# A change to a kernel

A Trainium2 kernel in Tile for eight cores. Each change is traced through the code before it is run; then its result is given, and at the end why.

## The inputs

From the reference program:

~~~python
D_MODEL = 1024
BATCH = 1
SEQ = 512
DEPTH = 2
GRID_W = 64
CTX_LEN = 256
N_MIXERS = 2
N_A_LAYERS = (DEPTH + N_MIXERS - 1) // N_MIXERS
N_B_LAYERS = DEPTH // N_MIXERS
DN_ALPHA = (2.0 * DEPTH) ** 0.25
DN_BETA = (8.0 * DEPTH) ** -0.25
LN_EPS = 1e-5
CHUNK = 128
ROWS_PER_CHUNK = CHUNK // GRID_W
A_WIDTH = D_MODEL
A_HEADS = 8
A_GROUP = A_WIDTH // A_HEADS
GLA_HEADS = 4
GLA_DK = D_MODEL // 2 // GLA_HEADS
GLA_DV = D_MODEL // GLA_HEADS
GLA_QK = GLA_HEADS * GLA_DK
GLA_V = GLA_HEADS * GLA_DV
GLA_GATE_RANK = 16
GLA_TAU = 16.0
GLA_CHUNK = 64
GLA_IN = 2 * GLA_QK + 2 * GLA_V + 2 * GLA_GATE_RANK
PEER_HEADS = 8
PEER_NKEYS = 128
PEER_EXPERTS = PEER_NKEYS * PEER_NKEYS
PEER_QDIM = 128
PEER_HALF = PEER_QDIM // 2
PEER_TOPK = 16
PEER_BLOCK = 128
kernel_name = "hybrid_chunkmlp_gla_peer_prefix_dit"
_drawn_inputs = setup_float32
def setup_float32(seed: int = 0) -> dict:
    key = jax.random.key(0)
    ks = jax.random.split(key, 24)
    f32 = jnp.float32
    def nrm(k, shape, s):
        return jax.random.normal(k, shape, f32) * s
    d = D_MODEL
    return {
        "x": nrm(ks[0], (BATCH, SEQ, d), 1.0),
        "c": nrm(ks[1], (BATCH, d), 1.0),
        "ctx": nrm(ks[2], (BATCH, CTX_LEN, d), 1.0),
        "c_ctx": nrm(ks[3], (d,), 1.0),
        "w_mod": nrm(ks[4], (DEPTH, d, 6 * d), 0.5 * d ** -0.5),
        "b_mod": nrm(ks[5], (DEPTH, 6 * d), 0.01),
        "ln_g": 1.0 + nrm(ks[6], (DEPTH, 2, d), 0.01),
        "ln_b": nrm(ks[7], (DEPTH, 2, d), 0.01),
        "a_w_in": nrm(ks[8], (N_A_LAYERS, d, 2 * A_WIDTH), d ** -0.5),
        "a_norm_g": 1.0 + nrm(ks[9], (N_A_LAYERS, A_WIDTH), 0.01),
        "a_norm_b": nrm(ks[10], (N_A_LAYERS, A_WIDTH), 0.01),
        "a_w_s": nrm(ks[11], (N_A_LAYERS, A_HEADS, CHUNK, CHUNK), CHUNK ** -0.5),
        "a_b_s": 1.0 + nrm(ks[12], (N_A_LAYERS, A_HEADS, CHUNK), 0.01),
        "a_w_out": nrm(ks[13], (N_A_LAYERS, A_WIDTH, d), DN_BETA * A_WIDTH ** -0.5),
        "b_w_in": nrm(ks[14], (N_B_LAYERS, d, GLA_IN), d ** -0.5),
        "b_w_gate": nrm(ks[15], (N_B_LAYERS, 2, GLA_GATE_RANK, GLA_QK), GLA_GATE_RANK ** -0.5),
        "b_gate_bias": nrm(ks[16], (N_B_LAYERS, 2, GLA_QK), 0.01),
        "b_gn_g": 1.0 + nrm(ks[17], (N_B_LAYERS, GLA_V), 0.01),
        "b_w_out": nrm(ks[18], (N_B_LAYERS, GLA_V, d), DN_BETA * GLA_V ** -0.5),
        "p_w_q": nrm(ks[19], (DEPTH, d, PEER_HEADS * PEER_QDIM), d ** -0.5),
        "p_keys": nrm(ks[20], (DEPTH, 2, PEER_NKEYS, PEER_HALF), PEER_HALF ** -0.5),
        "p_u": nrm(ks[21], (DEPTH, PEER_EXPERTS, d), d ** -0.5),
        "p_v": nrm(ks[22], (DEPTH, PEER_EXPERTS, d), DN_BETA),
    }
def setup_float32(seed=0):
    import zlib
    import numpy as np
    out = dict(_drawn_inputs(seed))
    spreads = {}
    factors = {'ctx': 6.189,
     'c_ctx': 8.0,
     'b_mod': 4.544,
     'a_norm_g': 37.309,
     'a_norm_b': 40.541,
     'a_b_s': 42.475,
     'b_w_gate': 3.952,
     'b_gate_bias': 8.0,
     'b_gn_g': 64.0}
    for name, (base, spread) in spreads.items():
        noise = np.random.default_rng([zlib.crc32(name.encode()), seed]).standard_normal(out[name].shape)
        drawn = base * np.exp(spread * noise) if base else spread * noise
        out[name] = __import__('jax').numpy.asarray(drawn.astype(out[name].dtype))
    for name, factor in factors.items():
        out[name] = (out[name] * factor).astype(out[name].dtype)
    return out
def setup_inputs():
    return {k: jnp.asarray(v).astype(jnp.bfloat16) for k, v in setup_float32(0).items()}
~~~

## The kernel

This version passes the check below. Parts that the changes do not touch are left out, as marked.

~~~python
import math
from concourse import mybir, bass
AF = mybir.ActivationFunctionType
OP = mybir.AluOpType
BF = mybir.dt.bfloat16
F32 = mybir.dt.float32
I32 = mybir.dt.int32
U16 = mybir.dt.uint16
GROUPS = [list(range(8))]
ALPHA = 4.0 ** 0.25
EPS = 1e-5
ALL8 = ("core_a", "core_b", "hbm")
NEG = -3.0e38
LAST = ((0, 512), (512, 768), (768, 1024))
def input_shard_spec():
    return {
                "w_mod": (None, None, ALL8),
        "b_mod": (None, ALL8),
        "a_norm_g": (None, ALL8),
        "a_norm_b": (None, ALL8),
        "a_w_s": (None, ALL8, None, None),
        "a_b_s": (None, ALL8, None),
        "b_gn_g": (None, ALL8),
        "p_u": (None, ALL8, None),
        "p_v": (None, ALL8, None),
    }
class K:
    def __init__(self, tc, ins, outs):
        self.tc, self.nc, self.ins, self.out = tc, tc.nc, ins, outs[0]
    def xchg(self, out, in_, stream=None, **kw):
        with self.tc.collective(replica_groups=GROUPS, shared_outs=[out], sems=1, stream=stream) as cc:
            (recv,) = cc.sems
            inc = cc.remote_dma_broadcast_einops(out, in_, remote_sem=recv, **kw)
            cc.wait_inc(recv, inc, acquire=[out])
    def xreduce(self, out, in_, pattern, stream=None):
        with self.tc.collective(replica_groups=GROUPS, shared_outs=[out], shared_ins=[in_], sems=1, stream=stream) as cc:
            (recv,) = cc.sems
            inc = cc.remote_dma_broadcast_einops(out, in_, remote_sem=recv, reduce=pattern, op=OP.add)
            cc.wait_inc(recv, inc, acquire=[out], acquire_for_writing=[in_])
    def bk(self):
        return self.psb.tile([128, 512], F32, name="bk", tag="bk")
    def sm(self, dt=F32):
        return self.pss.tile([128, 512 if dt == F32 else 1024], dt, name="sm", tag="sm")
    def table(self, name):
        self.nc.scalar.preload_act_table_set(name)
    def after(self, dst, src):
        self.nc.gpsimd.tensor_copy(dst, src)
    def consts(self, tp):
        nc, cp = self.nc, self.cp
        ii = tp.tile([128, 128], I32, name="ii")
        nc.gpsimd.iota(ii[:], [[1, 128]], base=0, channel_multiplier=0)
        pi = cp.tile([128, 1], I32, name="pi")
        nc.gpsimd.iota(pi[:], [[0, 1]], base=0, channel_multiplier=1)
        iof = tp.tile([128, 128], F32, name="iof")
        nc.vector.tensor_copy(iof[:], ii[:])
        pf = cp.tile([128, 1], F32, name="pf")
        nc.vector.tensor_copy(pf[:], pi[:])
        self.idf = cp.tile([128, 128], F32, name="idf")
        nc.vector.tensor_scalar(self.idf[:], iof[:], pf[:], None, OP.is_equal)
        self.idb = cp.tile([128, 128], BF, name="idb")
        nc.vector.tensor_copy(self.idb[:], self.idf[:])
        yield
        self.ik = cp.tile([128, 2, 128], I32, name="ik")
        nc.vector.tensor_copy(self.ik[:], ii[:].unsqueeze(1).to_broadcast([128, 2, 128]))
        jc = tp.tile([128, 1], F32, name="jc")
        nc.vector.tensor_scalar(jc[:], pf[:], 64.0, None, OP.is_ge)
        same = tp.tile([128, 128], F32, name="same")
        nc.vector.tensor_scalar(same[:], iof[:], 64.0, jc[:], OP.is_ge, OP.is_equal)
        self.gmask = cp.tile([128, 2, 128], F32, name="gmask")
        nc.vector.tensor_scalar(self.gmask[:, 0, :], iof[:], pf[:], None, OP.is_ge)
        nc.vector.tensor_scalar(self.gmask[:, 1, :], iof[:], pf[:], None, OP.is_le)
        nc.vector.tensor_mul(self.gmask[:], self.gmask[:], same[:].unsqueeze(1).to_broadcast([128, 2, 128]))
        self.csel = cp.tile([128, 2], F32, name="csel")
        nc.vector.tensor_copy(self.csel[:, 1:2], jc[:])
        nc.vector.tensor_scalar(self.csel[:, 0:1], jc[:], -1.0, 1.0, OP.mult, OP.add)
        self.gmex = cp.tile([128, 2, 128], F32, name="gmex")
        nc.vector.tensor_tensor(self.gmex[:], same[:].unsqueeze(1).to_broadcast([128, 2, 128]), self.gmask[:], OP.subtract)
        self.io8 = cp.tile([128, 128, 8], BF, name="io8")
        nc.vector.tensor_copy(self.io8[:], ii[:].unsqueeze(2).to_broadcast([128, 128, 8]))
        self.ones = cp.tile([128, 128], BF, name="ones")
        nc.vector.memset(self.ones[:], 1.0)
        self.inv256 = cp.tile([128, 128], BF, name="inv256")
        nc.vector.memset(self.inv256[:], 1.0 / 256.0)
        self.epst = cp.tile([128, 1], F32, name="epst")
        nc.vector.memset(self.epst[:], EPS)
        par = cp.tile([4, 1], I32, name="par")
        nc.vector.tensor_scalar(par[:], pi[0:4, :], 1, None, OP.bitwise_and)
        self.sel = cp.tile([4, 2], BF, name="sel")
        nc.vector.tensor_copy(self.sel[:, 1:2], par[:])
        nc.vector.tensor_scalar(self.sel[:, 0:1], self.sel[:, 1:2], -1.0, 1.0, OP.mult, OP.add)
    def vector_load(self):
        nc, cp, ins = self.nc, self.cp, self.ins
        rows = cp.tile([28, 128], BF, name="crows")
        nc.sync.dma_start(out=rows[0:8, :], in_=ins["c"][:, :].rearrange("o (k p) -> (o k) p", p=128))
        nc.sync.dma_start(out=rows[8:16, :], in_=ins["c_ctx"][:].rearrange("(k p) -> k p", p=128))
        nc.sync.dma_start(out=rows[16:28, :], in_=ins["b_mod"][:, :].rearrange("l (i p) -> (l i) p", p=128))
        return rows
    def vectors(self, rows):
        nc, cp, ins = self.nc, self.cp, self.ins
        ps = self.sm(BF)
        nc.tensor.transpose(ps[:, 0:28], rows[:], self.idb[0:28, 0:28])
        self.bm = cp.tile([128, 12], F32, name="bm")
        nc.vector.tensor_copy(self.bm[:], ps[:, 16:28])
        sc = cp.tile([128, 8, 2], F32, name="sc")
        nc.scalar.activation(sc[:].rearrange("p k g -> p g k"), ps[:, 0:16].rearrange("p (g k) -> p g k", g=2), AF.Silu)
        self.sc4 = cp.tile([128, 8, 4], BF, name="sc4")
        nc.vector.tensor_copy(self.sc4[:, :, 0:2], sc[:])
        nc.vector.tensor_sub(self.sc4[:, :, 2:4], sc[:], self.sc4[:, :, 0:2])
    def vectors2_load(self):
        nc, cp, ins = self.nc, self.cp, self.ins
        rows = cp.tile([67, 128], BF, name="vrows")
        nc.sync.dma_start(out=rows[64:65, :], in_=ins["a_norm_g"][:, :])
        nc.sync.dma_start(out=rows[65:66, :], in_=ins["a_norm_b"][:, :])
        nc.sync.dma_start(out=rows[66:67, :], in_=ins["b_gn_g"][:, :])
        nc.sync.dma_start(out=rows[0:32, :], in_=ins["ln_g"][:, :, :].rearrange("l j (k p) -> (l j k) p", p=128))
        nc.sync.dma_start(out=rows[32:64, :], in_=ins["ln_b"][:, :, :].rearrange("l j (k p) -> (l j k) p", p=128))
        return rows
    def vectors2(self, rows):
        nc, cp = self.nc, self.cp
        ps = self.sm(BF)
        nc.tensor.transpose(ps[:, 0:67], rows[:], self.idb[0:67, 0:67])
        self.vc = cp.tile([128, 67], F32, name="vc")
        nc.vector.tensor_copy(self.vc[:], ps[:, 0:67])
        self.lng = lambda l, j: self.vc[:, (l * 2 + j) * 8:(l * 2 + j) * 8 + 8]
        self.lnb = lambda l, j: self.vc[:, 32 + (l * 2 + j) * 8:32 + (l * 2 + j) * 8 + 8]
    def mod_load(self, l, gate=None):
        wm = self.modp.tile([128, 8, 768], BF, name="wm", tag="wm", bufs=1)
        for k in range(0, 8, 4):
            if gate is not None:
                self.after(wm[0:1, k, 0:1], gate)
            self.nc.sync.dma_start(out=wm[:, k:k + 4, :], in_=self.ins["w_mod"][l, k * 128:(k + 4) * 128, :].rearrange("(k p) c -> p k c", p=128))
        return wm
    def mod_layer(self, l, wm):
        nc = self.nc
        pm = self.modp.tile([128, 6, 4], F32, name=f"pm{l}")
        for kh in range(2):
            ps = self.sm() if l == 0 else self.bk()
            for i in range(6):
                for k in range(4 * kh, 4 * kh + 4):
                    nc.tensor.matmul(ps[:, 4 * i:4 * i + 4], lhsT=wm[:, k, i * 128:(i + 1) * 128], rhs=self.sc4[:, k, :], start=k % 4 == 0, stop=k % 4 == 3)
            pv = ps[:, 0:24].rearrange("p (i g) -> p i g", g=4)
            if kh == 0:
                nc.vector.tensor_copy(pm[:], pv)
                nc.vector.tensor_add(pm[:, :, 0:2], pm[:, :, 0:2], self.bm[:, 6 * l:6 * l + 6].unsqueeze(2).to_broadcast([128, 6, 2]))
            else:
                nc.vector.tensor_add(pm[:], pm[:], pv)
        mo = self.modp.tile([128, 6, 2], F32, name=f"mo{l}")
        nc.vector.tensor_add(mo[:], pm[:, :, 0:2], pm[:, :, 2:4])
        self.mo = mo
        mr = self.cp.tile([128, 6, 8, 2], F32, name=f"mr{l}")
        self.xchg(mr[:].rearrange("p a k g -> p (a k g)").rearrange("p (r f) -> p r f", r=8), mo[:].rearrange("p i g -> p (i g)"), repeat="R p f -> S p R f")
        return mr
    def mod_row(self, col, spans, t):
        nc = self.nc
        cb = [self.rowp.tile([128, 8, 128], BF, name="cb", tag="cb", bufs=4) for _ in range(2 if t.dtype == F32 else 1)]
        for g, a, b in spans:
            src = col[:, :, g:g + 1].to_broadcast([128, 8, b - a])
            nc.vector.tensor_copy(cb[0][:, :, a:b], src)
            if len(cb) > 1:
                nc.vector.tensor_tensor(cb[1][:, :, a:b], src, cb[0][:, :, a:b], OP.subtract)
        T = spans[-1][2]
        def go():
            for j in range(2):
                ps = self.sm()
                for k in range(4):
                    for i, c in enumerate(cb):
                        nc.tensor.matmul(ps[0:T, k * 128:(k + 1) * 128], lhsT=c[:, j * 4 + k, 0:T], rhs=self.idb[:], start=i == 0, stop=i == len(cb) - 1)
                nc.scalar.copy(t[:, j * 512:(j + 1) * 512], ps[0:T, :])
        return t, go
    def gb(self, l, j, sh, s, name):
        nc = self.nc
        G = self.cp.tile([128, 8, 2], F32, name=name + "G")
        B = self.cp.tile([128, 8, 2], F32, name=name + "B")
        g = self.lng(l, j).unsqueeze(2).to_broadcast([128, 8, 2])
        b = self.lnb(l, j).unsqueeze(2).to_broadcast([128, 8, 2])
        nc.vector.scalar_tensor_tensor(G[:], s, 1.0, g, OP.add, OP.mult)
        nc.vector.scalar_tensor_tensor(B[:], s, 1.0, b, OP.add, OP.mult)
        nc.vector.tensor_add(B[:], B[:], sh)
        return G, B
    def load_ut(self, l, gate=None, extra=None, e0=0, ne=0, egate=None):
        nc = self.nc
        UT = self.tabp.tile([128, 16, 8, 128], BF, name="UT", tag="UT", bufs=1)
        box, ring = {}, []
        self.box = box
        def load(us, et):
            nc.sync.dma_start(out=us, in_=self.ins["p_u"][l, et * 128:(et + 2) * 128, :].rearrange("(a p) d -> p a d", p=128))
        for i, et in enumerate(range(e0, e0 + ne, 2)):
            us = extra[:, 2 * i:2 * i + 2, :]
            self.after(us[0:1, 0, 0:1], egate)
            load(us, et)
            box[et] = us
        def unit(et):
            if et % 2 == 0 and et not in box:
                us = self.tabp.tile([128, 2, 1024], BF, name="ust", tag="ust", bufs=2)
                ring.append(et)
                if gate is not None and len(ring) <= 2:
                    self.after(us[0:1, 0, 0:1], gate)
                load(us[:], et)
                box[et] = us
            ps = self.sm(BF)
            for k in range(8):
                nc.tensor.transpose(ps[:, k * 128:(k + 1) * 128], box[et - et % 2][:, et % 2, k * 128:(k + 1) * 128], self.idb[:])
            nc.scalar.copy(UT[:, et].rearrange("p k e -> p (k e)"), ps[:])
        self.units = [lambda et=et: unit(et) for et in range(16)]
        return UT
    def fill(self, n=16):
        for u in self.units[:n]:
            u()
        self.units = self.units[n:]
    def load_ut2(self):
        self.UT = self.load_ut(1)
    def ut_extra(self, wov):
        for et in (4, 6):
            us = wov[:, 4 + et:6 + et, :]
            self.after(us[32:64, 0, 0:1], self.redl[:, 1023:1024])
            self.nc.sync.dma_start(out=us, in_=self.ins["p_u"][1, et * 128:(et + 2) * 128, :].rearrange("(a p) d -> p a d", p=128))
            self.box[et] = us
    def keys_load(self, l):
        nc = self.nc
        kn = self.cp.tile([128, 2, 64], BF, name=f"kn{l}")
        nc.sync.dma_start(out=kn[:], in_=self.ins["p_keys"][l].rearrange("h k d -> k h d"))
        return kn
    def load_keys(self, l):
# ... lines 224 to 227 left out
        if l == 1:
            kb = self.cp.tile([128, 128], BF, name="kb1")
            nc.vector.tensor_copy(kb[:], ps[:, 0:128])
            return kb
        kb = self.cp.tile([128, 256], BF, name=f"kb{l}")
# ... lines 233 to 236 left out
    def rstd(self, out, var, tp, nm):
        v = self.nc.vector
        shp = list(out.shape)
        a = tp.tile(shp, F32, name=nm + "a")
        t = tp.tile(shp, F32, name=nm + "t")
        z = tp.tile(shp, F32, name=nm + "z")
# ... lines 243 to 252 left out
    def ln_core(self, y, n, r0, r1, sfx="", have=False, act=True):
        nc = self.nc
        T = r1 - r0
        if have:
            st = self.st[r0:r1]
        else:
            st = self.lnp.tile([96, 2, 6], F32, name="st" + sfx)[r0:r1]
            for j in range(2):
                nc.vector.bn_stats(st[:, j, :], y[r0:r1, j * 512:(j + 1) * 512])
        mv = self.lnp.tile([96, 2], F32, name="mv" + sfx)[r0:r1]
        nc.vector.bn_aggr(mv, st.rearrange("p a b -> p (a b)"))
        rs = self.lnp.tile([96, 1], F32, name="rs" + sfx)[r0:r1]
        if act:
            lv = self.lnp.tile([96, 1], F32, name="lv" + sfx)[r0:r1]
            nc.scalar.activation(lv, mv[:, 1:2], AF.Ln, bias=self.epst[r0:r1, :])
            nc.scalar.activation(rs, lv, AF.Exp, scale=-0.5)
        else:
            v = nc.vector
            tt = self.lnp.tile([96, 3], F32, name="nt" + sfx)[r0:r1]
# ... lines 272 to 282 left out
    def load_lr(self, l, j, T):
        nc = self.nc
        lr = self.lnp.tile([96, 2, 1024], BF, name="lr")
        nc.sync.dma_start(out=lr[0:T, 0, :], in_=self.ins["ln_g"][l, j:j + 1, :].partition_broadcast(T))
        nc.sync.dma_start(out=lr[0:T, 1, :], in_=self.ins["ln_b"][l, j:j + 1, :].partition_broadcast(T))
        return lr
    def resid(self, n, lr, T, eng):
        nc = self.nc
        eng.tensor_mul(n[0:T, :], n[0:T, :], lr[0:T, 0, :])
        eng.tensor_add(n[0:T, :], n[0:T, :], lr[0:T, 1, :])
        return n
    def to_hT(self, n, r0, r1, G, B, hi, lo, h32):
        nc = self.nc
        T = r1 - r0
# ... lines 297 to 300 left out
        parts = [(0, 0, 64), (1, 64, 96)] if r0 == 0 and r1 == 96 else [(0, 0, 64)] if r0 == 0 else [(1, 0, 32)]
        pa = pp[1][:, 0:5 * T].rearrange("p (k t) -> p k t", t=T)
        tm = self.cp.tile([128, 5, 64], F32, name="tm")
        def scaled(dst):
            for k in range(3):
                for g, a, b in parts:
                    nc.scalar.activation(dst[:, k, a:b], o(k)[:, a:b], AF.Identity, bias=B[:, k, g:g + 1], scale=G[:, k, g:g + 1])
            for g, a, b in parts:
                bc = lambda x: x[:, 3:8, g:g + 1].to_broadcast([128, 5, b - a])
                nc.vector.tensor_tensor(tm[:, :, 0:b - a], pa[:, :, a:b], bc(G), OP.mult)
                nc.vector.tensor_tensor(dst[:, 3:8, a:b], tm[:, :, 0:b - a], bc(B), OP.add)
        scaled(hi)
# ... lines 313 to 316 left out
    def chunk_mlp(self, pool, rows, con):
        nc, ins = self.nc, self.ins
        vr = self.vectors2_load()
        ws = pool.tile([128, 128], BF, name="ws")
        nc.sync.dma_start(out=ws[:], in_=ins["a_w_s"][0, 0, :, :])
        xn = pool.tile([128, 6, 1024], BF, name="xn")
        nc.sync.dma_start(out=xn[:, 0:4], in_=ins["x"][0].rearrange("(t p) d -> p t d", p=128))
        wiv = pool.tile([128, 8, 128], BF, name="wiv")
        wiu = pool.tile([128, 8, 128], BF, name="wiu")
        wi_src = lambda c: ins["a_w_in"][0, :, bass.ds(self.pid * 128 + c, 128)].rearrange("(k p) c -> p k c", p=128)
        nc.sync.dma_start(out=wiv[:], in_=wi_src(1024))
        self.vectors(rows)
# ... lines 329 to 332 left out
        wsT = pool.tile([128, 128], BF, name="wsT")
# ... lines 334 to 336 left out
        cst = pool.tile([128, 128], F32, name="cst")
# ... lines 338 to 344 left out
        bsb = pool.tile([128, 128], BF, name="bsb")
        self.after(bsb[0:1, 0:1], mo)
        nc.sync.dma_start(out=bsb[:], in_=ins["a_b_s"][0, 0:1, :].partition_broadcast(128))
        xo = self.modp.tile([96, 1024], BF, name="xo")
        nc.sync.dma_start(out=xo[0:64, :], in_=ins["x"][0, bass.ds(self.pid * 64, 64), :])
        nc.sync.dma_start(out=xo[64:96, :], in_=ins["ctx"][0, bass.ds(self.pid * 32, 32), :])
        self.kn = [self.keys_load(l) for l in range(2)]
        wov = self.tabp.tile([128, 16, 1024], BF, name="V", tag="V", bufs=1)
# ... lines 353 to 355 left out
        xT = self.cp.tile([128, 8, 768], BF, name="he", tag="he", bufs=1)
        def xt(t):
            ps = self.sm(BF)
            for k in range(8):
                nc.tensor.transpose(ps[:, k * 128:(k + 1) * 128], xn[:, t, k * 128:(k + 1) * 128], self.idb[:])
            eng = nc.scalar.copy if t % 2 else nc.vector.tensor_copy
            eng(xT[:, :, t * 128:(t + 1) * 128], ps[:].rearrange("p (k t) -> p k t", t=128))
# ... lines 363 to 365 left out
        s1 = pool.tile([128, 8, 2], F32, name="s1p")
        nc.vector.tensor_scalar(s1[:], s, 1.0, None, OP.add)
        wsp = self.tabp.tile([128, 4, 8, 256], BF, name="wq", tag="wq", bufs=1)
# ... lines 369 to 372 left out
        def w32(c0, g, act):
            w = pool.tile([128, 8, 128], F32, name="w32", tag="w32", bufs=3)
            if act:
                for k in range(8):
                    nc.scalar.mul(w[:, k, :], w_in[c0][:, k, :], s1[:, k, g:g + 1])
            else:
                nc.gpsimd.tensor_mul(w[:], w_in[c0][:], bcs(g))
            return w
        def hi(c0, g, n=1):
            for k in range(0, 8, 8 // n):
                ks = slice(k, k + 8 // n)
                nc.vector.tensor_mul(whi[g][:, ks, c0:c0 + 128], w_in[c0][:, ks, :], bcs(g)[:, ks, :])
        def lo(c0, g, w, eng):
            eng.tensor_sub(wlo[g][:, :, c0:c0 + 128], w[:], whi[g][:, :, c0:c0 + 128])
        hi(128, 0, 2)
        wv = [w32(128, 0, False), w32(128, 1, True)]
        shs = pool.tile([128, 8, 4], BF, name="shs")
# ... lines 390 to 393 left out
        vg = pool.tile([128, 6, 128], F32, name="vg")
        stt = pool.tile([128, 6, 6], F32, name="stt")
        pv = {}
        def vmm(t, w):
            g = 0 if t < 4 else 1
            if w is whi:
                pv[t] = self.bk() if t < 4 else self.sm()
            for k in range(8):
                nc.tensor.matmul(pv[t][:, 0:128], lhsT=xT[:, k, t * 128:(t + 1) * 128], rhs=w[g][:, k, 128:256], start=w is whi and k == 0, stop=False)
# ... lines 403 to 408 left out
        bv = pool.tile([4, 2, 128], BF, name="bv")
# ... lines 410 to 433 left out
        str_ = pool.tile([128, 8, 36], F32, name="str")
        self.usr = pool.tile([128, 8, 192], BF, name="usr")
        self.xchg(str_[:], stt[:].rearrange("p a b -> p (a b)"), repeat="R p f -> S p R f")
        self.UT = self.load_ut(0, self.usr[0:1, 0, 0:1], wov[:, 8:16], 0, 8, str_[0:1, 0, 0:1])
        psc = self.sm()
        for k in range(8):
            nc.tensor.matmul(psc[:, 0:4], lhsT=wiu[:, k, :], rhs=shs[:, k, :], start=k == 0, stop=k == 7)
        bu = pool.tile([128, 4], F32, name="bu")
        nc.vector.tensor_copy(bu[:], psc[:, 0:4])
        bus = pool.tile([128, 2], F32, name="bus")
        nc.vector.tensor_add(bus[:], bu[:, 0:2], bu[:, 2:4])
        nc.vector.tensor_add(cst[:], cst[:], bsb[:])
        ug = pool.tile([128, 768], F32, name="ug")
        for g, (a, b) in enumerate(((0, 512), (512, 768))):
            ps = self.sm()
            for k in range(8):
# ... lines 450 to 453 left out
        self.g1[0], go = self.mod_row(mr[:, 2], ((0, 0, 64), (1, 64, 96)), self.modp.tile([96, 1024], F32, name="g1_0"))
        rows = [self.mod_row(mr[:, 5], ((g, 0, 128),), self.cp.tile([128, 1024], BF, name=f"g2_0{g}")) for g in range(2)]
        self.g2[0] = [r[0] for r in rows]
        self.GB2 = [self.gb(0, 0, mr[:, 3], mr[:, 4], "m02"), None]
        mv = pool.tile([128, 6, 2], F32, name="mv6")
        for t in range(6):
            nc.vector.bn_aggr(mv[:, t, :], str_[:, :, t * 6:(t + 1) * 6])
        rs = pool.tile([128, 6], F32, name="rs6")
        self.rstd(rs[:], mv[:, :, 1], pool, "r6")
        vn = pool.tile([128, 6, 128], F32, name="vn", tag="w32", bufs=3)
        vhi = pool.tile([128, 6, 128], BF, name="vhi")
        vlo = pool.tile([128, 6, 128], BF, name="vlo")
# ... lines 466 to 474 left out
        us = pool.tile([128, 768], F32, name="us", tag="w32", bufs=3)
# ... lines 476 to 486 left out
        uss = pool.tile([128, 8, 2, 96], BF, name="uss")
# ... lines 488 to 491 left out
        usr = self.usr
        self.xchg(usr[:], uss[:].rearrange("p s h t -> p s (h t)"), rearrange="R p S f -> S p R f")
        self.wq_load(0, usr[0:1, 0, 0:1])
        self.wm1 = self.mod_load(1, usr[0:1, 0, 0:1])
# ... lines 496 to 507 left out
    def ysum(self, pss, g1, x, T):
        nc = self.nc
        y = self.lnp.tile([96, 1024], F32, name="y")
        self.st = self.lnp.tile([96, 4, 6], F32, name="st")
        for j in range(4):
            cs = slice(j * 256, j * 256 + 256)
            nc.vector.tensor_mul(y[0:T, cs], pss[j][0:T, 0:256], g1[:, cs])
            nc.vector.scalar_tensor_tensor(y[0:T, cs], x[0:T, cs], ALPHA, y[0:T, cs], OP.mult, OP.add)
            nc.vector.bn_stats(self.st[0:T, j, :], y[0:T, cs])
        return y
    def mods1(self, mr):
        self.GB1 = self.gb(0, 1, mr[:, 0], mr[:, 1], "m11")
        self.GB2[1] = self.gb(1, 0, mr[:, 3], mr[:, 4], "m12")
    def rows1(self):
        mr = self.mr1
        self.g1[1], go1 = self.mod_row(mr[:, 2], ((0, 0, 64),), self.cp.tile([64, 1024], BF, name="g1_1"))
        t, go2 = self.mod_row(mr[:, 5], ((0, 0, 128),), self.cp.tile([128, 1024], BF, name="g2_1"))
        self.g2[1] = [t]
        return go1, go2
    def load_v(self, l, gate):
        V = self.tabp.tile([128, 16, 1024], BF, name="V", tag="V", bufs=1)
        for q in range(4):
            self.after(V[0:1, q * 4, 0:1], gate)
            self.nc.sync.dma_start(out=V[:, q * 4:(q + 1) * 4, :], in_=self.ins["p_v"][l, q * 512:(q + 1) * 512, :].rearrange("(e p) d -> p e d", p=128))
        return V
    def peer(self, l, n, lr, T, pool, mid):
        nc, ins = self.nc, self.ins
        hl = pool.tile([128, 2, 8, T], BF, name="hhl", tag="P", bufs=2)
        hi, lo, h32 = hl[:, 0], None, None
        if l == 0:
            lo, h32 = hl[:, 1], pool.tile([128, 8, T], F32, name="h32", tag="P", bufs=2)[:]
        self.to_hT(n, 0, T, *self.GB2[l], hi, lo, h32)
        he = self.cp.tile([128, 8, 8 * T], BF, name="he", tag="he", bufs=1)
        self.xchg(he[:], hi.rearrange("p k t -> p (k t)"), repeat="R p f -> S p R f")
        V = self.load_v(l, he[0:1, 0, 0:1])
        if l == 0:
# ... lines 544 to 550 left out
        qhl = pool.tile([128, 2, 2, 4 * T], BF, name="qhl", tag="Wr", bufs=2)
# ... lines 552 to 562 left out
        UT = self.UT
        G = pool.tile([128, 16, 8, T], BF, name="G")
# ... lines 565 to 583 left out
        if l == 0:
            Q, H = T, 8
            sEs = [wp.tile([T, 4, 2, 128], F32, name=f"sE{i}", tag="Ws", bufs=2) for i in range(2)]
# ... lines 587 to 597 left out
            v1 = wp.tile([T, 8, 2, 16], F32, name="v1")
            self.top16([(v1[:, h, p], sEs[h // 4][:, h % 4, p, :]) for h in range(8) for p in range(2)], wp, T, 128, NEG)
        else:
            Q, H = 128, 4
            sE = wp.tile([128, 8, 128], F32, name="sE", tag="Ws", bufs=2)
# ... lines 603 to 614 left out
            vs = wp.tile([128, 8, 16], F32, name="vs")
            self.top16([(vs[:, h], sE[:, h, :]) for h in range(8)], wp, 128, 128, NEG)
            v1 = wp.tile([128, 4, 2, 16], F32, name="v1")
# ... lines 618 to 620 left out
        idi = wp.tile([Q, H, 2, 16], I32, name="idi")
# ... lines 622 to 626 left out
        cs = wp.tile([Q, H, 50], F32, name="cs")
        ck = wp.tile([Q, H, 50], F32, name="ck")
        for dst, src, eng in ((cs, v1, nc.vector), (ck, idx, nc.gpsimd)):
            off = 0
            for a, na, nb in ((0, 1, 16), (1, 1, 8), (2, 1, 5), (3, 1, 4), (4, 1, 3), (5, 3, 2), (8, 8, 1)):
# ... lines 632 to 642 left out
        t16 = wp.tile([Q, H, 16], F32, name="t16")
        self.top16([(t16[:, h], cs[:, h, :]) for h in range(H)], wp, Q, 50, NEG)
        mx = t16[:, :, 0:1]
        msk = wp.tile([Q, H, 50], F32, name="msk")
        nc.vector.tensor_tensor(msk[:], cs[:], t16[:, :, 15:16].to_broadcast([Q, H, 50]), OP.is_ge)
        e16 = wp.tile([Q, H, 16], F32, name="e16")
        nc.vector.tensor_tensor(e16[:], t16[:], mx.to_broadcast([Q, H, 16]), OP.subtract)
        ec = cs
        nc.vector.tensor_tensor(ec[:], cs[:], mx.to_broadcast([Q, H, 50]), OP.subtract)
        nc.scalar.activation(e16[:], e16[:], AF.Exp)
        nc.scalar.activation(ec[:], ec[:], AF.Exp)
        Z = wp.tile([Q, H], F32, name="Z")
        nc.vector.tensor_reduce(Z[:], e16[:], mybir.AxisListType.X, OP.add)
        nc.vector.reciprocal(Z[:], Z[:])
        wb = wp.tile([Q, H, 50], BF, name="wb")
        nc.vector.tensor_tensor(wb[:], ec[:], Z[:].unsqueeze(2).to_broadcast([Q, H, 50]), OP.mult)
        wbi = wp.tile([Q, H, 50], I32, name="wbi")
# ... lines 660 to 663 left out
        p16 = wp.tile([Q, H, 16], F32, name="p16")
        self.top16([(p16[:, h], pk[:, h, :]) for h in range(H)], wp, Q, 50, 0.0)
        p16i = p16[:].bitcast(I32).rearrange("p h k -> p (h k)")
        un = wp.tile([Q, 3, H * 16], I32, name="msk", tag="msk")
# ... lines 668 to 670 left out
        ub = wp.tile([Q, 3, H * 16], BF, name="ub")
# ... lines 672 to 682 left out
        tl = wp.tile([128, 3, T], BF, name="tl")
        nc.vector.tensor_copy(tl[:], pst[:, 0:384].rearrange("p (a b) -> p a b", a=3)[:, :, 0:T])
        NG = T // 16
        order = [0, 1, 4, 5, 2, 3] if NG == 6 else list(range(NG))
        wr4 = self.tabp.tile([128, 4, 8, 256], BF, name="wq", tag="wq", bufs=1)
        Wr = {g: wr4[:, g] for g in range(4)}
        mm1(1)
        for g in order:
            if g >= 4:
                w = pool.tile([128, 8, 256], BF, name="Wr", tag="Wr", bufs=2)
                Wr[g] = w[:]
            Ws = wp.tile([128, 8, 16, 16], BF, name="Ws", tag="Ws", bufs=2)
            for t8 in range(2):
                t0 = g * 16 + t8 * 8
                A = wp.tile([128, 128, 8], BF, name="A", tag="A", bufs=2)
                B = wp.tile([128, 128, 8], BF, name="B", tag="B", bufs=2)
# ... lines 699 to 711 left out
                if g == order[0] and t8 == 0:
                    mm1(1)
            self.xchg(Wr[g], Ws[:].rearrange("p s i t -> p s (i t)"), rearrange="R p S f -> S p R f")
            mm1(1)
        self.Pq = {}
        mm1(len(left) - 1)
        self.start_P(order[0], G, Wr, pool, 0, 8)
        mm1(1)
        red = self.lnp.tile([96, 1024], BF, name="red")
        self.redl = red[32:64, :]
        self.start_P(order[0], G, Wr, pool, 8, 16)
        return G, Wr, red, V, wp
    def top16(self, rows, wp, Q, n, low):
        v = self.nc.vector
        for i in range(0, len(rows), 4):
            part = rows[i:i + 4]
            tmp = wp.tile([Q, 4, 128], F32, name="tk", tag="tk", bufs=1)
            for o, x in part:
                v.max(o[:, 0:8], x)
            for q, (o, x) in enumerate(part):
                v.match_replace(tmp[:, q, 0:n], o[:, 0:8], x, low)
            for q, (o, x) in enumerate(part):
                v.max(o[:, 8:16], tmp[:, q, 0:n])
    def start_P(self, g, G, Wr, pool, e0, e1):
        if g not in self.Pq:
            self.Pq[g] = pool.tile([128, 16, 8, 16], BF, name="P", tag="P", bufs=2)
        self.nc.vector.tensor_mul(self.Pq[g][:, e0:e1], G[:, e0:e1, :, g * 16:(g + 1) * 16], Wr[g][:, :, e0 * 16:e1 * 16].rearrange("p r (i t) -> p i r t", t=16))
    def values(self, l, gs, G, Wr, red, V, pool, nxt, hook=None, hj=0):
        nc = self.nc
        for q, g in enumerate(gs):
            P = self.Pq[g]
            n = gs[q + 1] if q + 1 < len(gs) else nxt
            pt = pool.tile([128, 1024], BF, name="pt", tag="pt", bufs=2)
            for j, (a, b) in enumerate(LAST if g == 3 else ((0, 512), (512, 1024))):
                cs = slice(a, b)
                ps = self.bk()
                for e in range(16):
                    nc.tensor.matmul(ps[:, 0:b - a], lhsT=P[:, e].rearrange("p r t -> p (r t)"),
                                     rhs=V[:, e, cs], start=e == 0, stop=e == 15)
                if j == 0 and n is not None:
                    self.start_P(n, G, Wr, pool, 0, 16)
                if j == hj and hook is not None:
                    hook()
                nc.vector.tensor_mul(pt[:, cs], ps[:, 0:b - a], self.g2[l][g // 4][:, cs])
                if g == 3:
                    self.xreduce(red[g * 16:(g + 1) * 16, cs], pt[:, cs], "R (S j) f -> S j f", stream=("red", "red2", "red3")[j])
            if g != 3:
                self.xreduce(red[g * 16:(g + 1) * 16, :], pt[:], "R (S j) f -> S j f", stream="red")
    def load_gla(self, gp):
        nc, ins = self.nc, self.ins
        wg = self.wg = gp.tile([128, 8, 576], BF, name="wg")
        nc.gpsimd.memset(wg[:, :, 512:576], 0.0)
        w = ins["b_w_in"][0]
        for o, c, n in ((128, self.head * 128 + 512, 128), (256, self.pid * 128 + 1024, 128), (0, self.head * 128, 128),
                        (384, self.pid * 128 + 2048, 128)):
            nc.sync.dma_start(out=wg[:, :, o:o + n], in_=w[:, bass.ds(c, n)].rearrange("(k p) c -> p k c", p=128))
        for d in range(2):
            nc.sync.dma_start(out=wg[:, :, 512 + 32 * d:528 + 32 * d], in_=w[:, 3072 + 16 * d:3088 + 16 * d].rearrange("(k p) c -> p k c", p=128))
        self.wgate = gp.tile([49, 256], BF, name="wgate")
# ... lines 771 to 774 left out
        self.gnh = gp.tile([128, 1], F32, name="gnh")
        nc.gpsimd.tensor_scalar(self.gnh[:], self.vc[:, 66:67], 0.5, None, OP.mult)
    def gla_front(self, n, r0, r1, he, hi, stream):
        self.to_hT(n, r0, r1, *self.GB1, hi, None, None)
        self.xchg(he, hi.rearrange("p k t -> p (k t)"), stream=stream, repeat="R p f -> S p R f")
    def proj(self, o, M, c0, rhs, ks=range(8)):
        for k in ks:
            self.nc.tensor.matmul(o, lhsT=self.wg[:, k, c0:c0 + M], rhs=rhs(k), start=k == 0, stop=k == 7)
    def gl_proj(self, NT, rhs, gp, nm, between=lambda: None):
        nc = self.nc
        glT = gp.tile([49, NT], BF, name="glT" + nm)
        nc.gpsimd.memset(glT[32:49, :], 1.0)
        ps = self.sm()
        self.proj(ps[0:64, 0:NT], 64, 512, rhs, range(4))
        between()
        self.proj(ps[0:64, 0:NT], 64, 512, rhs, range(4, 8))
        nc.vector.tensor_copy(glT[0:48, :], ps[0:48, 0:NT])
        return glT
    def gates(self, NT, glT, gp, nm):
        nc = self.nc
        sp = gp.tile([128, NT // 128, 2, 128], F32, name="sp" + nm)
        for t2 in range(NT // 256):
            ps = self.sm()
            for t in range(2):
                nc.tensor.matmul(ps[:, t * 256:(t + 1) * 256], lhsT=glT[0:49, (t2 * 2 + t) * 128:(t2 * 2 + t + 1) * 128],
                                 rhs=self.wgate[:], start=True, stop=True)
            nc.scalar.activation(sp[:, t2 * 2:t2 * 2 + 2].rearrange("p t d c -> p (t d c)"), ps[:], AF.Softplus, scale=-1.0)
        return sp
    def decays(self, NT, sp, gp, nm):
        nc = self.nc
        n = NT // 64
        ps = self.bk()
        for d in range(2):
            for t in range(NT // 128):
                nc.tensor.matmul(ps[:, d * n + 2 * t:d * n + 2 * t + 2], lhsT=sp[:, t, d, :], rhs=self.csel[:], start=True, stop=True)
        dec = gp.tile([128, 2, n], F32, name="dec" + nm)
        return dec, lambda: nc.scalar.activation(dec[:].rearrange("p d n -> p (d n)"), ps[:, 0:2 * n], AF.Exp, scale=-1.0 / 16)
    def tokmajor(self, src, n, dst):
        nc = self.nc
        ps = self.sm(BF)
        for t in range(n):
            nc.tensor.transpose(ps[:, t * 128:(t + 1) * 128], src[:, t * 128:(t + 1) * 128], self.idb[:])
        nc.vector.tensor_copy(dst.rearrange("p n c -> p (n c)"), ps[:, 0:n * 128])
    def gla_ctx(self, he, gp):
# ... lines 819 to 825 left out
        kf = gp.tile([128, 256], F32, name="kfc")
# ... lines 827 to 829 left out
        vT = gp.tile([128, 256], BF, name="vTc")
# ... lines 831 to 837 left out
        E = gp.tile([128, 2, 256], F32, name="Ec")
# ... lines 839 to 841 left out
        vt = gp.tile([128, 2, 128], BF, name="vtc")
        self.tokmajor(vT[:], 2, vt[:])
        ken = gp.tile([128, 2, 256], BF, name="kenc")
        nc.vector.tensor_mul(ken[:], E[:], kf[:].unsqueeze(1).to_broadcast([128, 2, 256]))
        ket = gp.tile([128, 4, 128], BF, name="ketc")
        self.tokmajor(ken[:].rearrange("p d t -> p (d t)"), 4, ket[:])
        self.S = [gp.tile([128, 128], F32, name=f"S{d}") for d in range(2)]
# ... lines 849 to 858 left out
    def gla(self, he, xres, wo, pool):
        nc, ins = self.nc, self.ins
# ... lines 861 to 865 left out
        kf = pool.tile([128, 512], F32, name="kf")
# ... lines 867 to 870 left out
        kin = pool.tile([128, 2, 512], BF, name="kin")
        ken = pool.tile([128, 2, 512], BF, name="ken")
        qin = pool.tile([128, 2, 512], BF, name="qin")
        ket = pool.tile([128, 2, 4, 128], BF, name="ket")
# ... lines 875 to 877 left out
        dec = pool.tile([128, 2, 8], F32, name="decl")
        def decx(d):
            nc.scalar.activation(dec[:, d], pb[d][:].rearrange("p (n c) -> p n c", c=64)[:, :, 63 if d == 0 else 0], AF.Exp, scale=-1.0 / 16)
        self.proj(psv[:], 128, 256, rhs, range(4, 8))
        vT = pool.tile([128, 512], BF, name="vT")
        vt = pool.tile([128, 4, 128], BF, name="vt")
        psq = self.bk()
        self.proj(psq[:], 128, 0, rhs)
        qf = pool.tile([128, 512], F32, name="qf")
        E2, E1 = [], []
        for d in range(2):
            E2.append(pool.tile([128, 512], F32, name="E", tag="E", bufs=4))
# ... lines 890 to 897 left out
        for d in range(2):
            E1.append(pool.tile([128, 512], F32, name="E", tag="E", bufs=4))
# ... lines 900 to 905 left out
        snd = pool.tile([128, 8, 2, 64], BF, name="snd")
        th = pool.tile([128, 512], F32, name="E", tag="E", bufs=4)
        Sb = pool.tile([128, 2, 8, 128], BF, name="Sb")
        KV = {}
        def kv(i, d):
            c = i if d == 0 else 7 - i
            KV[d] = self.sm()
            pr = slice((c % 2) * 64, (c % 2) * 64 + 64)
            nc.tensor.matmul(KV[d][:, 0:128], lhsT=ket[pr, d, c // 2, :], rhs=vt[pr, c // 2, :], start=True, stop=True)
        at = [None] * 4
        def att(m):
            ts = slice(m * 128, (m + 1) * 128)
            ps = self.sm()
            for d in range(2):
                nc.tensor.matmul(ps[:, d * 128:(d + 1) * 128], lhsT=kin[:, d, ts], rhs=qin[:, d, ts], start=True, stop=True)
            at[m] = pool.tile([128, 2, 128], BF, name="at", tag="at", bufs=4)
            nc.vector.tensor_tensor(at[m][:], ps[:, 0:256].rearrange("p (d c) -> p d c", d=2), self.gmask[:], OP.mult)
        for i in range(8):
# ... lines 924 to 926 left out
            for d in range(2):
                c = i if d == 0 else 7 - i
                S = self.S[d]
# ... lines 930 to 938 left out
        nc.vector.scalar_tensor_tensor(th[:], th[:], 1.0, psr[:, 0:512], OP.add, OP.mult)
        nc.scalar.activation(snd[:, :, 1, :], th[:].rearrange("p (s t) -> p s t", t=64), AF.Copy, scale=self.gnh[:])
        pso = self.bk()
        for m in range(4):
            ts = slice(m * 128, (m + 1) * 128)
            for d in range(2):
                nc.tensor.matmul(pso[:, ts], lhsT=vt[:, m, :], rhs=at[m][:, d], start=d == 0, stop=False)
            for d in range(2):
                for cc in range(2):
                    c = 2 * m + cc
                    cs = slice(c * 64, (c + 1) * 64)
                    nc.tensor.matmul(pso[:, cs], lhsT=Sb[:, d, c], rhs=qin[:, d, cs], start=False, stop=d == 1 and cc == 1)
        nc.vector.tensor_copy(snd[:, :, 0, :], pso[:, 0:512].rearrange("p (s t) -> p s t", t=64))
        rc = pool.tile([128, 8, 2, 64], BF, name="rc")
        self.xchg(rc[:].rearrange("p r a t -> p r (a t)"), snd[:].rearrange("p s a t -> p s (a t)"), rearrange="R p S f -> S p R f")
        self.table("natural_log_exp_and_others")
        self.fill(2)
        ov = rc[:, :, 0, :].rearrange("p (h f) t -> p h f t", f=2)
        rvw = rc[:, :, 1, :].rearrange("p (h f) t -> p h f t", f=2)
        psm = self.sm()
        for f in range(2):
            nc.tensor.matmul(psm[:, 0:256], lhsT=self.inv256[:], rhs=ov[:, :, f, :], start=f == 0, stop=f == 1)
        oc = pool.tile([128, 4, 2, 64], F32, name="oc")
        mub = psm[:, 0:256].rearrange("p (h t) -> p h t", t=64).unsqueeze(2).to_broadcast([128, 4, 2, 64])
        nc.vector.tensor_tensor(oc[:], ov, mub, OP.subtract)
        sq = pool.tile([128, 4, 2, 64], BF, name="sq")
        nc.scalar.activation(sq[:], oc[:], AF.Square)
        psv = self.sm()
        for f in range(2):
            nc.tensor.matmul(psv[:, 0:256], lhsT=self.inv256[:], rhs=sq[:, :, f, :], start=f == 0, stop=f == 1)
        nc.gpsimd.tensor_mul(oc[:], oc[:], rvw)
        ve = pool.tile([128, 256], F32, name="veg")
        lv = pool.tile([128, 256], F32, name="lvg")
        nc.scalar.activation(lv[:], psv[:, 0:256], AF.Ln, bias=self.epst[:])
        nc.scalar.activation(ve[:], lv[:], AF.Exp, scale=-0.5)
        self.fill(2)
        yr = pool.tile([128, 4, 2, 64], BF, name="yr")
        nc.vector.tensor_tensor(yr[:], oc[:], ve[:].rearrange("p (h t) -> p h t", t=64).unsqueeze(2).to_broadcast([128, 4, 2, 64]), OP.mult)
        pss = [self.bk() for _ in range(4)]
        for j in range(4):
            for r in range(8):
                nc.tensor.matmul(pss[j][0:64, 0:256], lhsT=yr[:, r // 2, r % 2, :], rhs=wo[:, r, j * 256:(j + 1) * 256],
                                 start=r == 0, stop=r == 7)
        return self.ysum(pss, self.g1[1], xres, 64)
    def wq_load(self, l, gate):
        self.wq = self.tabp.tile([128, 8, 1024], BF, name="wq", tag="wq", bufs=1)
        self.after(self.wq[0:1, 0, 0:1], gate)
        self.nc.sync.dma_start(out=self.wq[:], in_=self.ins["p_w_q"][l].rearrange("(k p) d -> p k d", p=128))
    def run(self):
        tc, nc, ins = self.tc, self.nc, self.ins
        self.pid = nc.sync.partition_id()
        self.head = nc.sync.snap(self.pid // 2)
        self.g1, self.g2 = [None, None], [None, None]
        def stage(name, side=None):
            return tc.alloc_tile_pool(name=name, bufs=1, side=side, reuse_waits="tile")
        def add_res(y, xres, red, r0, r1):
            nc.vector.scalar_tensor_tensor(y[r0:r1, :], xres[r0:r1, :], ALPHA, red[r0:r1, :], OP.mult, OP.add)
        def add_lat(y, xres, red):
            self.st = self.lnp.tile([96, 3, 6], F32, name="st3")
            for j, (a, b) in enumerate(LAST):
                nc.vector.scalar_tensor_tensor(y[0:64, a:b], xres[0:64, a:b], ALPHA, red[0:64, a:b], OP.mult, OP.add)
                nc.vector.bn_stats(self.st[0:64, j, :], y[0:64, a:b])
                yield
        ET = mybir.EngineType
        with tc.manual_schedule(engines={ET.PE, ET.Activation, ET.DVE}), \
                tc.sbuf_pool(name="cp", bufs=1) as self.cp, tc.sbuf_pool(name="lnp", bufs=1) as self.lnp, \
                tc.sbuf_pool(name="tabp", bufs=1) as self.tabp, \
                tc.psum_pool(name="psb", bufs=4) as self.psb, tc.psum_pool(name="pss", bufs=4) as self.pss:
            newy = lambda: self.lnp.tile([96, 1024], F32, name="y")
            newn = lambda: self.lnp.tile([96, 1024], F32, name="n")
            self.modp, pool = stage("modp", "right"), stage("mlp")
            self.rowp = self.modp
            rows = self.vector_load()
            self.wm0 = self.mod_load(0)
            con = self.consts(pool)
            next(con)
            y = self.chunk_mlp(pool, rows, con)
            n = newn()
            self.ln_core(y, n, 0, 96, have=True)
            self.fill(2)
            lr = self.load_lr(0, 0, 96)
            pool.release()
            pool = stage("peer0")
            def mid():
                self.mr1 = self.mod_layer(1, self.wm1)
                self.modp.release()
                return stage("wp0", "right")
            G, Wr, red, V, wp = self.peer(0, n, lr, 96, pool, mid)
            wp.release()
            gp = stage("gp", "right")
            self.load_gla(gp)
            lr = self.load_lr(0, 1, 64)
            self.load_ut2()
            self.rowp = gp
            gos = self.rows1()
            self.values(0, [0], G, Wr, red, V, pool, 1)
            for go in gos:
                go()
            self.values(0, [1, 4, 5], G, Wr, red, V, pool, 2)
            y = newy()
            self.values(0, [2], G, Wr, red, V, pool, 3)
            add_res(y, n, red, 64, 96)
            self.ln_core(y, n, 64, 96, "c", act=False)
            he = self.cp.tile([128, 8, 768], BF, name="he", tag="he", bufs=1)
            hel, hec = he[:, :, 256:768], he[:, :, 0:256]
            self.table("softplus")
            self.values(0, [3], G, Wr, red, V, pool, None,
                        lambda: self.gla_front(n, 64, 96, hec, gp.tile([128, 8, 32], BF, name="hic")[:], "ctx"), 1)
            more = self.gla_ctx(hec, gp)
            next(more)
            parts = add_lat(y, n, red)
            next(parts)
            next(more)
            self.table("natural_log_exp_and_others")
            wov = self.tabp.tile([128, 16, 1024], BF, name="V", tag="V", bufs=1)
            self.ut_extra(wov)
            for _ in parts:
                pass
            self.ln_core(y, n, 0, 64, have=True)
            self.fill(1)
            hil = gp.tile([128, 8, 64], BF, name="hil")
            self.to_hT(n, 0, 64, *self.GB1, hil[:], None, None)
            helv = he[:, :, 256:768]
            for i in range(2):
                self.xchg(helv[:, :, i * 256:(i + 1) * 256], hil[:, 4 * i:4 * i + 4].rearrange("p k t -> p (k t)"), stream=(None, "he2")[i], repeat="R p f -> S p R f")
            next(more)
            self.fill(3)
            next(more, None)
            self.table("softplus")
            xres = self.resid(n, lr, 64, nc.vector)
            pool.release()
            pool = stage("gla")
            wo = wov[:, 0:8]
            self.after(wo[0:1, 0, 0:1], hel[0:1, 0, 256:257])
            nc.sync.dma_start(out=wo, in_=ins["b_w_out"][0].rearrange("(k p) d -> p k d", p=128))
            self.wq_load(1, hel[0:1, 0, 256:257])
            self.fill(2)
            y = self.gla(hel, xres, wo, pool)
            n = newn()
            self.ln_core(y, n, 0, 64, have=True)
            self.fill(2)
            lr = self.load_lr(1, 0, 64)
            pool.release()
            gp.release()
            pool = stage("peer1")
            G, Wr, red, V, wp = self.peer(1, n, lr, 64, pool, lambda: stage("wp1", "right"))
            lr = self.load_lr(1, 1, 64)
            self.values(1, [0, 1, 2, 3], G, Wr, red, V, pool, None)
            y = newy()
            self.table("natural_log_exp_and_others")
            for _ in add_lat(y, n, red):
                pass
            rs = self.ln_core(y, None, 0, 64, have=True)
            fo = pool.tile([64, 1024], BF, name="fo")
            fr = pool.tile([64, 2, 8, 512], BF, name="G", tag="G")
            halves = [slice(0, 512), slice(512, 1024)]
            for cs in halves:
                nc.vector.scalar_tensor_tensor(n[0:64, cs], y[0:64, cs], rs[0], lr[0:64, 0, cs], OP.subtract, OP.mult)
            for j, cs in enumerate(halves):
                nc.vector.scalar_tensor_tensor(fo[:, cs], n[0:64, cs], rs[1], lr[0:64, 1, cs], OP.mult, OP.add)
                self.xchg(fr[:, j], fo[:, cs], stream=("red", None)[j], repeat="R p f -> S p R f")
                nc.sync.dma_start(out=self.out[0][:, cs].rearrange("(r p) d -> p r d", p=64), in_=fr[:, j])
            pool.release()
            wp.release()
def kernel(tc, ins, outs):
    K(tc, ins, outs).run()
~~~

## The check

Each version is built for the chip and then run in the instruction-level simulator with its race detector on. The run must end, and the outputs must be finite and agree with the reference within bounds. A version can fail by a data race, a semaphore race, a deadlock, NaN or inf, wrong values, a read of memory that it has not written, or a refusal by the build. The simulator fills memory that was never written with NaN and refuses most reads of bytes that still belong to an earlier tile. Tile gives a tile its slot at its first write; tiles of one tag take their slots in the order in which the code first writes them, while other ready work may be reordered; a deadlock over slots is found when the kernel is built. The race detector takes semaphore waits and drains, with what follows from them, as order. Queue order serves between TensorE's matmuls and transposes, except in the row-tile case below; on another engine it does not order a compute instruction's write after an earlier compute instruction's read, whatever the distance. It also counts as data races, when nothing orders them, two engines on one PSUM bank and 32-partition quadrant, reads included; two matmuls from different row tiles of one tiling mode into one bank and quadrant; and two Pool instructions in which different Q7 cores both read or both write the same 16 partitions, the cores being counted from each operand's start partition. A wait on an engine's compute instruction covers its earlier compute instructions. Most reads of SBUF or PSUM bytes last written under another tensor's name are refused, padding included.

## Change 1, to the kernel above

~~~diff
--- before.py
+++ after.py
@@ -1,5 +1,6 @@
 import math
 from concourse import mybir, bass
+from concourse.libnrt import PhysicalAddress, get_dma_mask_from_physical, logical_to_physical_core_id
 AF = mybir.ActivationFunctionType
 OP = mybir.AluOpType
 BF = mybir.dt.bfloat16
@@ -37,6 +38,25 @@
             (recv,) = cc.sems
             inc = cc.remote_dma_broadcast_einops(out, in_, remote_sem=recv, reduce=pattern, op=OP.add)
             cc.wait_inc(recv, inc, acquire=[out], acquire_for_writing=[in_])
+    def to_first(self, outs, ins, then):
+        tc = self.tc
+        with tc.collective(replica_groups=GROUPS, shared_outs=[o[0] for o in outs], sems=len(outs)) as cc:
+            for arm in tc.SwitchCoreId([mybir.EngineType.Pool, mybir.EngineType.SP], n=128):
+                r = arm.logical % 8
+                me, to = (logical_to_physical_core_id(c, 0, trn_type="TRN2") for c in (arm.logical, arm.logical - r))
+                pa = PhysicalAddress.from_phys(to, node_id=0)
+                mask = get_dma_mask_from_physical(me, to)
+                for j, i in enumerate(ins):
+                    cc.remote_dma(outs[j][r], i, remote_sem=cc.sems[j], pid=pa.pnc, routing_id=pa.rid, dma_engine_mask=mask)
+                if r == 0:
+                    inc = 0
+                    for k in range(8):
+                        c = logical_to_physical_core_id(arm.logical + k, 0, trn_type="TRN2")
+                        inc += bin(get_dma_mask_from_physical(c, to)).count("1")
+                    for j in range(len(ins)):
+                        cc.wait_inc(cc.sems[j], inc, acquire=[o for o in outs[j]])
+                    for j in range(len(ins)):
+                        then(j)
     def bk(self):
         return self.psb.tile([128, 512], F32, name="bk", tag="bk")
     def sm(self, dt=F32):
@@ -1096,8 +1116,9 @@
                 nc.vector.scalar_tensor_tensor(n[0:64, cs], y[0:64, cs], rs[0], lr[0:64, 0, cs], OP.subtract, OP.mult)
             for j, cs in enumerate(halves):
                 nc.vector.scalar_tensor_tensor(fo[:, cs], n[0:64, cs], rs[1], lr[0:64, 1, cs], OP.mult, OP.add)
-                self.xchg(fr[:, j], fo[:, cs], stream=("red", None)[j], repeat="R p f -> S p R f")
-                nc.sync.dma_start(out=self.out[0][:, cs].rearrange("(r p) d -> p r d", p=64), in_=fr[:, j])
+            def store(j):
+                nc.sync.dma_start(out=self.out[0][:, halves[j]].rearrange("(r p) d -> p r d", p=64), in_=fr[:, j])
+            self.to_first([[fr[:, j, r] for r in range(8)] for j in range(2)], [fo[:, cs] for cs in halves], store)
             pool.release()
             wp.release()
 def kernel(tc, ins, outs):
~~~

### Trace

1. Hunk by hunk.
   - Hunk 1 imports `PhysicalAddress`, `get_dma_mask_from_physical` and `logical_to_physical_core_id`.
   - Hunk 2 adds `to_first`: one collective, `sems=len(outs)`, a per-core switch on Pool and SP, point-to-point `remote_dma`, and waits and stores only in arms with `r == 0`.
   - Hunk 3 drops two `xchg` calls and two unconditional stores at the end of `run`. It defines `store(j)` and calls `to_first` with slices of `fr` (tag "G") and `fo`. No PSUM bank, pool tag or tile shape changes.

2. Shapes. `fr` is `[64, 2, 8, 512]` BF, so `fr[:, j, r]` is `[64, 512]`. The source `fo[:, cs]` is `[64, 512]`, with `halves` of `slice(0, 512)` and `slice(512, 1024)`. First trip: r=0, j=0 writes `fr[:, 0, 0]`, bytes 0 to 1023 of a partition. A middle trip: r=3, j=1 starts at element (8+3)*512 = 5632, byte 11264, and ends at 12288. Last trip: r=7, j=1 ends at element 16*512 = 8192, byte 16384, which is the tile's end. The sixteen destinations are disjoint and cover the tile, so the indices hold.

3. Store layout. `self.out[0][:, halves[j]].rearrange("(r p) d -> p r d", p=64)` has 512 rows, hence r=8 and p=64, giving `[64, 8, 512]`. The source `fr[:, j]` is `[64, 8, 512]`. Rank r owns rows 64r to 64r+63, since `xo` was loaded with `bass.ds(self.pid * 64, 64)`. Destination index r therefore lands in the right rows, as the removed `"R p f -> S p R f"` did. Values agree on the receiving core.

4. Who is the target? For logical 0, r=0 and the target is 0. For logical 5, r=5 and the target is 0. For logical 7, r=7 and the target is 0. For arms above 7, for example 13, r=5 and the target is 8. `GROUPS` holds ranks 0 to 7, so an eight-core run takes arms 0 to 7 and all send to 0. Each sender indexes by its own r, so no two write one slice.

5. Count on the semaphore. Does the receiver's `inc` match what arrives? A sender passes `dma_engine_mask=mask` with `mask = get_dma_mask_from_physical(me, to)`. The receiver sums `bin(get_dma_mask_from_physical(c, to)).count("1")` over k=0..7, including k=0, its own send. Both sides evaluate the same function with the same pair. If every mask had m bits, the wait would be 8m; with 16 bits it would be 128. The Trainium skill (DMA: Bandwidth & Descriptors) says that each participating engine's last descriptor posts a strongly ordered +1 after that engine's data, and that only the full count means all data landed. It also warns that the posted total may be padded to 16 whatever the engine count. How a masked remote DMA pads is not stated there. The mask and the sum are at least consistent with one increment per masked engine; this stays a residual risk.

6. Could one half's completion satisfy the other's wait? Each j has its own `cc.sems[j]`: the sends use `remote_sem=cc.sems[j]` and the wait uses the same j. The warning about two in-flight DMAs sharing a semaphore does apply to the eight senders of one j, but the wait needs the sum of all of them, so no early completion can replace a missing one. Closed by `cc.wait_inc(cc.sems[j], inc, ...)`.

7. Is the store ordered behind arrival? In arm 0 the sequence is sends for j=0,1, wait j=0, wait j=1, store 0, store 1. The wait carries `acquire=[o for o in outs[j]]`, all eight slices, and `store(j)` reads exactly those. The read thus depends on the acquired slices. No core's send depends on the wait: the sends come before it in the arm, and arms 1 to 7 have no `cc.wait_inc`.

8. Is `fr` free on core 0 before a peer writes? `shared_outs=[o[0] for o in outs]` names only `fr[:, 0, 0]` and `fr[:, 1, 0]`. The other fourteen slices are not named, a suspicion of a race with reads of G. G for l=1 is `[128, 16, 8, 64]` BF: 16384 bytes a partition, the same slot. Its readers are the `start_P` multiplies on VectorE. `fr` takes the slot as a whole tile at its first write, and a slot is handed over once the earlier tile's accessors are done. The named slices therefore bring the wait for the entire slot, and nothing else writes `fr` before. The unnamed slices have no earlier access of their own. Closed by `fr = pool.tile([64, 2, 8, 512], BF, name="G", tag="G")`.

9. Is `fo` complete before it is sent? Both halves are written by `scalar_tensor_tensor(fo[:, cs], ...)` in the loop before `to_first`. Both sends read the same tile through `in_` slices `i`, so they follow as read after write. The old code sent half 0 before half 1 was written; the new code only delays it. `pool.release()` comes after the call, so `fo` outlives the reads. Nothing overwrites `fo`.

10. Engine legality. `fo` and `fr` are SBUF, and both dtypes are bf16, so no cast is asked for; `nc.sync.dma_start` runs on SP, which is in the switch's engine list `[Pool, SP]`. No PSUM operand appears. Both semaphores sit in one collective with `sems=2`. No crossbar transpose is in flight: all printed transposes are `nc.tensor.transpose`, so the remote-write hang condition has no party. How the builder accepts a plain DMA inside a switch inside a collective is unknown builder behaviour, not evidence of a refusal.

11. Cores 1 to 7. `then(j)` stands under `if r == 0`, so these cores never store to `self.out`. The removed code had each core store all 512 rows into its own copy, since eight cores writing one shared copy would have been unordered. If the check compares every core's copy, seven copies stay unwritten and come out NaN. If it takes the first core's result, nothing is lost. The printed lines give only `input_shard_spec`, and no output rule. This is the largest open point.

12. Partial correction to step 5: the self-send also goes through `remote_dma` with a mask from `me == to`; it is counted at k=0 by the same call, so no special case is missed even if that mask differs from the others.

13. Weighing. No printed line shows a race, a miscount, a bad index or an early read. The open risks rank as: the output left unwritten on cores 1 to 7 (NaN if compared), then builder acceptance of the undeclared slices and nested store, then increment padding. The riskiest new access is core 0's read of `fr[:, j]` after seven peers' writes, closed by `cc.wait_inc(cc.sems[j], inc, acquire=[o for o in outs[j]])`. The forecast is that the version will pass, with moderate confidence.

Verdict before the run: it passes the check (chance of passing: 57 in 100).

### Result

The version passed the check.

## Why change 1 passed

A near version read memory that it had not written, or went out of bounds:

~~~text
concourse.bass_interp.WorkerFailure: Worker process crashed during simulation: 2 (exit code 1), 3 (exit code 1), 4 (exit code 1), 5 (exit code 1), 6 (exit code 1), 7 (exit code 1), 8 (exit code 1)
Worker 2 raised RuntimeError: Attempt to read data for sbuf tensor G_3825 (id: 320) accessed memory that's potentially conflicting with
- G_3090 (line 586, id: 260)
(The other workers' errors are in this exception's `raised`, and on stderr.)
~~~

From that version to this one:

~~~diff
--- before.py
+++ after.py
@@ -41,12 +41,10 @@
     def to_first(self, outs, ins, then):
         tc = self.tc
-        route = {}
         with tc.collective(replica_groups=GROUPS, shared_outs=[o[0] for o in outs], sems=len(outs)) as cc:
-            for arm in tc.SwitchCoreId([mybir.EngineType.Pool], n=128):
+            for arm in tc.SwitchCoreId([mybir.EngineType.Pool, mybir.EngineType.SP], n=128):
                 r = arm.logical % 8
                 me, to = (logical_to_physical_core_id(c, 0, trn_type="TRN2") for c in (arm.logical, arm.logical - r))
                 pa = PhysicalAddress.from_phys(to, node_id=0)
                 mask = get_dma_mask_from_physical(me, to)
-                route[arm.logical] = bin(mask).count("1")
                 for j, i in enumerate(ins):
                     cc.remote_dma(outs[j][r], i, remote_sem=cc.sems[j], pid=pa.pnc, routing_id=pa.rid, dma_engine_mask=mask)
@@ -58,6 +56,6 @@
                     for j in range(len(ins)):
                         cc.wait_inc(cc.sems[j], inc, acquire=[o for o in outs[j]])
-            for j in range(len(ins)):
-                then(j)
+                    for j in range(len(ins)):
+                        then(j)
     def bk(self):
         return self.psb.tile([128, 512], F32, name="bk", tag="bk")
~~~

The place where this could most easily break is the read of `fr` by the output store. Every send goes to `arm.logical - r`, so with the eight cores of `GROUPS` only the first core receives anything in `fr`. On the other seven no instruction writes that tile. Its tag "G" slot still holds the bytes of the layer's `G`. The check refuses most reads of bytes that still belong to an earlier tile.

The near version ran `then(j)` after the switch, on every core. Its message reports failures in workers 2 to 8 and none in worker 1, and worker 2 reads `G_3825` over `G_3090`. Only `fr` and the tile in `peer` have the name "G", and line 586 of that version is `G = pool.tile([128, 16, 8, T], BF, name="G")` in `peer`: line 564 of the kernel, moved down by the 22 lines that the version adds above it. So the tile read is `fr`. Seven failing workers match the seven cores that receive nothing.

The passing version puts `for j in range(len(ins)): then(j)` under `if r == 0`, and adds `mybir.EngineType.SP` to the switch, since the store is an `nc.sync.dma_start`.

On the receiving core, `cc.wait_inc` executes nothing itself. It makes the later reads of the slices in `acquire=[o for o in outs[j]]` wait for `inc`. That list holds all eight slices that `store(j)` reads. `inc` sums the bits of the masks for k = 0 to 7, from the same function that gives each sender its mask, and each half has its own semaphore.

The trace in hindsight. The forecast was right. Steps 5 and 6 match the count on the receiver, with the padding left open in step 5, and step 7 rightly rests the order on the acquired slices. Step 11 comes nearest to the tested fault, since it places `then(j)` under `if r == 0`. It weighs only missing output on the seven cores and misses that a store there would read a tile never written.

Step 7 is false in "wait j=0, wait j=1, store 0, store 1": `cc.wait_inc` executes nothing, and each store waits for its own slices' count.

Step 8, "The named slices therefore bring the wait for the entire slot", is a guess about the builder.

The result settles three doubts: the check does not need the other seven cores' stores, the build accepts the store inside the switch, and the summed count works in the simulator. It settles nothing about the chip.

To carry over. When an all-core exchange becomes a send to one core, check that every later read of the receive tile runs only on the core that received it, and that this read's engine is in the switch's list.
